# A change to a kernel

A Trainium2 kernel in raw Bass. Each change is traced through the code before it is run; then its result is given, and at the end why.

## The inputs

From the reference program:

~~~python
D_MODEL = 1024
BATCH = 1
SEQ = 512
DEPTH = 2
N_MEM = 256
XA_HEADS = 4
XA_HD = D_MODEL // XA_HEADS
W_A = D_MODEL
H_A = 8
HD_A = W_A // H_A
CONV_A = 4
C_RG = 8.0
W_B = D_MODEL // 2
POOL_WINDOWS = (2, 4, 8, 16)
G_B = len(POOL_WINDOWS)
HD_B = W_B // G_B
IN_AB = 2 * W_A + W_B
OUT_AB = W_A + W_B
CONV_C = 31
D_FF = 3 * D_MODEL
CONV_F = 3
EPS = 1e-6
N_EVEN = (DEPTH + 1) // 2
N_ODD = DEPTH // 2
DEPTH_2 = 1
GRID_W = 64
HEAD_DIM = 64
RWKV_HEADS = 8
RWKV_WIDTH = RWKV_HEADS * HEAD_DIM
DECAY_RANK = 64
ICLR_RANK = 64
GATE_RANK = 128
NA_HEADS = 8
NA_WIDTH = NA_HEADS * HEAD_DIM
NA_MAX_WIN_ROWS = 8
NA_WIN_COLS = 16
N_GROUPS = 4
EXPERTS_PER_GROUP = 8
N_EXPERTS = N_GROUPS * EXPERTS_PER_GROUP
D_EXPERT = 256
TOP_K_IN_GROUP = 2
RMS_EPS = 1e-6
GN_EPS = 64e-5
NEG_INF = -1e30
RWKV_COLS = 3 * RWKV_WIDTH + 2 * DECAY_RANK + 2 * ICLR_RANK + GATE_RANK
NA_COLS = 3 * NA_WIDTH
GATE_COLS = 2 * D_MODEL
IN_COLS = RWKV_COLS + NA_COLS + GATE_COLS
def setup_inputs(seed=0):
    out = dict(first_inputs(seed))
    for name, value in second_inputs(seed + 1).items():
        if name != "x":
            out[name + "_2"] = value
    return out
def setup_inputs(seed=0):
    import zlib
    import numpy as np
    out = dict(_drawn_inputs(seed))
    spreads = {}
    factors = {'a_gate_x_b': 4.694,
     'a_gate_a_b': 8.0,
     'c_b_pw1': 3.386,
     'c_ln_b': 3.149,
     'xa_norm': 4.07,
     'xa_mem_norm': 2.908,
     'lnx_g_2': 2.937,
     'lnx_b_2': 6.447,
     'q_gain_2': 8.0,
     'k_gain_2': 8.0,
     'rpb_2': 7.654,
     'b_gate_2': 8.0,
     'b_router_group_2': 46.943,
     'b_router_expert_2': 3.135}
    for name, (base, spread) in spreads.items():
        noise = np.random.default_rng([zlib.crc32(name.encode()), seed]).standard_normal(out[name].shape)
        drawn = base * np.exp(spread * noise) if base else spread * noise
        out[name] = __import__('jax').numpy.asarray(drawn.astype(out[name].dtype))
    for name, factor in factors.items():
        out[name] = (out[name] * factor).astype(out[name].dtype)
    return out
~~~

## The kernel

This version passes the check below. Parts that the changes do not touch are left out, as marked.

~~~python
import itertools
import math
from contextlib import ExitStack
import numpy as np
import concourse.bass as bass
from concourse import mybir
F32 = mybir.dt.float32
F32R = mybir.dt.float32r
U8 = mybir.dt.uint8
U32 = mybir.dt.uint32
ALU = mybir.AluOpType
ACT = mybir.ActivationFunctionType
AX_X = mybir.AxisListType.X
P = 128
D = 1024
S = 512
# ... lines 17 to 27 left out
GRID_W = 64
HEAD = 64
# ... lines 30 to 34 left out
CHUNK = 64
# ... lines 36 to 65 left out
    at, n = {}, 0
    for key, _, _ in _vector_names():
        at[key] = n
# ... lines 69 to 71 left out
        at[key] = n
        n += taps * width // P
    for key in ("q_gain", "k_gain"):
        at[key] = n
# ... lines 76 to 102 left out
SUMS = CHUNK + 1
def _window():
    col = np.arange(GRID_W)
# ... lines 106 to 146 left out
    same = (p[:, None] % QUARTER == np.arange(QUARTER)[None, :]).astype(np.float32)
    return np.concatenate([rows.reshape(P, -1), same], axis=1)
def _level_masks():
    t, s = np.arange(P)[:, None] % CHUNK, np.arange(CHUNK)[None, :]
    masks = []
    for l in range(LEVELS):
        half = 1 << l
        block = (t // (2 * half) == s // (2 * half)) & (t // half > s // half)
        masks += [block, (t // (2 * half) == s // (2 * half)) & (t // half < s // half)]
    return np.ascontiguousarray(np.stack(masks, axis=1).astype(np.float32))
def _places(arrays):
    at, n = {}, 0
    for k, v in arrays.items():
        at[k] = (n, v.shape[1])
# ... lines 161 to 166 left out
    def mark(self, *event):
        self.count += self.step
        assert self.value.get(event, self.count) == self.count, event
        self.value[event] = self.count
        return self.sem, self.step
    def at(self, *event):
        return self.sem, (self.value.get(event, self.step) if Line.counting else self.value[event])
    def now(self):
        return self.sem, self.count
# ... lines 176 to 181 left out
    def then_inc(self, *args):
        return self
    def wait_ge(self, *args):
        return self
def build(nc, stream, vectors, consts, rconsts, x_in, mem_in, gates_w, group_w, lora_w,
# ... lines 187 to 189 left out
    def line(name, step=1):
        lines.append(Line(stack.enter_context(nc.semaphore(name)), step))
# ... lines 192 to 195 left out
    def sb(ctx, name, shape, dt=F32):
        one = ctx.enter_context(nc.sbuf_tensor(name, shape, dt))
        over = math.prod(shape[1:]) * (1 if dt == U8 else 4) % 64
        if 0 < over <= 32:
            ctx.enter_context(nc.sbuf_tensor(f"fill{next(fill)}", [P, 8], F32))
        return one
# ... lines 202 to 207 left out
    col, n_vec = _columns()
    vec = sb(stack, "vec_sb", [P, n_vec])
    c_at, n_const = _places(_consts())
    cst = sb(stack, "const_sb", [P, n_const])
    bank = [stack.enter_context(nc.psum_tensor(f"bank{i}", [P, S], F32)) for i in range(8)]
# ... lines 213 to 215 left out
    def vcol(name, i=0):
        return vec[:, col[name] + i:col[name] + i + 1]
    plan = _plan()
    n_units = len(plan)
    mixers_at = plan.index(("o_na", 0))
# ... lines 221 to 291 left out
    PREP_STEPS, DIR_STEPS, TAIL_STEPS, NEXT_AT = 8, 22, 5, 16
# ... lines 293 to 299 left out
    with ExitStack() as ph:
# ... lines 301 to 336 left out
        for d in range(2):
            of_direction(d, "B", "K", "Bh", "Kh")
# ... lines 339 to 344 left out
        rw_up = sb(ph, "rw_lora_w", [P, 3, RW])
        rw_rkv0 = sb(ph, "rw_rkv0", [P, 3, S])
# ... lines 347 to 353 stand in the diff
    ring2 = open_ring(second_half, "_2")
    with ExitStack() as ph:
# ... lines 356 to 403 left out
    pe_kk, act_kk, dve_kk = line("pe_kk"), line("act_kk"), line("dve_kk")
    pe_rw = [line(f"pe_rwkv{d}") for d in range(2)]
# ... lines 406 to 430 left out
    def take_bank(T, name, freed_by, *event):
        b = bank_turn[0] % 7
        assert bank_of.get(name, b) == b, name
        bank_turn[0] += 1
        if bank_freed[b]:
            T.wait_ge(*bank_freed[b][0].at(*bank_freed[b][1]))
        bank_freed[b] = (freed_by, event)
        bank_of[name] = b
        return bank[b]
    def held(*name):
        return bank[bank_of[name]]
# ... lines 442 to 462 left out
    def dve_split(V, m):
        V.wait_ge(*w_hi.at(m))
        V.tensor_tensor(ring(m)["lo"][m % SLOTS][:, :], ring(m)["raw"][m % RAW][:, :],
                        ring(m)["hi"][m % SLOTS][:, :].bitcast(F32), ALU.subtract).then_inc(*w_lo.mark(m))
# ... lines 467 to 472 left out
    def matmul(T, out_ap, lhsT, rhs, first=True, last=True):
        return T.matmul(out_ap, lhsT, rhs, start=first, stop=last, skip_group_check=True)
# ... lines 475 to 478 left out
    def project(T, n, cols, c, acts, tiles, b, done, event, ready=None, width=S, rest=None, between=None):
# ... lines 480 to 492 left out
    def stt(V, out_ap, in0, scalar, in1, op0, op1):
        return V.scalar_tensor_tensor(out=out_ap, in0=in0, scalar=scalar, in1=in1, op0=op0, op1=op1)
    def ts(V, out_ap, a, s1, s2, op0, op1=None):
        return V.tensor_scalar(out_ap, a, s1, None, op0) if s2 is None else V.tensor_scalar(out_ap, a, s1, s2, op0, op1)
    NORMS = ["ab_norm", "xa_norm0", "f_norm0", "c_norm", "xa_norm1", "f_norm1", None, "norm1_g", "norm2_g"]
# ... lines 498 to 504 left out
    def act_norm_tile(A, i, j, x_ready, xg_free=None, square_free=None):
# ... lines 506 to 518 left out
        elif NORMS[i] is not None:
            if xg_free:
                A.wait_ge(*xg_free)
            A.activation(xg_of(i)[0][:, j, :], x[:, j, :], ACT.Identity,
                         scale=vcol(NORMS[i], j)).then_inc(*act_norm.mark(i, "hi", j))
# ... lines 524 to 590 left out
    def pe_out(T, units, cols, acts, tiles, done, tag, i=None, ready=None, opened=None, after=None, together=False):
# ... lines 592 to 607 left out
    def act_out(A, units, cols, added, tag, i, xg_free, square_free, beside=None, after=None, taken=0):
# ... lines 609 to 620 left out
    def dve_out(V, units, cols, done, added, tag, i=None, bias=None, beside=None, after=None, taken=0):
# ... lines 622 to 638 left out
        if i is not None and i not in (6, 8):
# ... lines 640 to 703 left out
    def pe_mixer(T):
# ... lines 705 to 762 left out
        pe_out(T, units_of("ab_out_a", 4), 2 * P, (ab_y_hi, ab_y_lo), range(KT), pe_ab, ("xa",), 1,
               ready=lambda k: dve_ab.at("y_lo", k), opened={j: range(4, KT) for j in range(ab_open)},
               after=pe_xa_begin)
    def act_decay(A):
        A.wait_ge(*dve_ab.at("s"))
        A.activation(decay_e, decay_s, ACT.Exp, scale=-1.0).then_inc(*act_ab.mark("decay_exp"))
    def act_mixer(A):
        def head(h):
# ... lines 771 to 774 left out
            A.activation(ab_xr[:, h % 2, :], ab_zr[:, h % 2, :], ACT.Identity, scale=ab_tap(h)(CONV_A - 1),
                         bias=vcol("a_conv_b", h)).then_inc(*act_ab.mark("xr", h))
# ... lines 777 to 867 left out
    def dve_mixer(V):
# ... lines 869 to 1033 left out
        dve_out(V, out_a, 2 * P, pe_ab, dve_ab, ("xa",), 1, beside=dve_memory,
                after=dve_xa_begin, taken=1)
# ... lines 1036 to 1043 left out
    def act_memory(A, u):
        m = xa[0]
        for k in (2 * u, 2 * u + 1):
            A.wait_ge(*dve_ab.at("y_lo", KT - 1))
            A.wait_ge(*mem_load[k % 2].at(k))
            A.activation(m["m_hi"][:, k, :], xa_mem[:, k % 2, :], ACT.Identity,
                         scale=vcol("xa_mem_norm0", k)).then_inc(*act_xa.mark(0, "m_hi", k))
# ... lines 1051 to 1091 left out
    def act_xa_begin(A):
        act_take(A, place[("wk0", 0)])
        A.wait_ge(*pe_xa.at("mem_sum"))
        A.activation(xa_m_rstd[:, :], held("mem_sum")[:, 0:N_MEM], ACT.Sqrt, scale=1.0 / D,
                     bias=const("eps")).then_inc(*act_xa.mark("m_root"))
# ... lines 1097 to 1191 left out
    def act_xa_stage(A, l):
# ... lines 1193 to 1196 left out
        for h in range(XA_HEADS):
            act_take(A, place[(f"wv{l}", h)])
            for pair in range(2):
# ... lines 1200 to 1204 left out
                for u in range(2):
                    A.activation(m["p"][:, pair, u, :], sc[:, u, :], ACT.Exp, scale=XA_HD ** -0.5,
                                 bias=st[:, 2 + u:3 + u], accum_out=st[:, 4 + u:5 + u]).then_inc(
# ... lines 1208 to 1302 left out
    def act_ffn(A, l):
        m, i = ffn[l], f_norm_before(l)
        for p in range(3):
            for j in range(KT):
# ... lines 1307 to 1309 left out
                A.activation(m["g"][:, s, :], m["z"][:, s, :], ACT.Identity, scale=f_tap(l, ch)(CONV_F - 1),
                             bias=vcol(f"f_dw_b{l}", ch)).then_inc(*act_f.mark(l, "g", ch))
# ... lines 1312 to 1415 left out
    def act_conformer(A):
# ... lines 1417 to 1419 left out
        for k in range(KT):
            A.activation(xa[1]["m_hi"][:, k, :], c_mem[:, k, :], ACT.Identity,
                         scale=vcol("xa_mem_norm1", k)).then_inc(*act_xa.mark(1, "m_hi", k))
        for j in range(KT):
# ... lines 1424 to 1430 left out
            A.activation(c_h[:, j, :], c_t1[:, i, :], ACT.Identity, scale=c_tap(j)(CONV_C - 1),
                         bias=vcol("c_dw_b", j)).then_inc(*act_c.mark("last_tap", j))
# ... lines 1433 to 1648 left out
    def act_second(A, first):
# ... lines 1650 to 1664 left out
        def qk_root(t, c):
# ... lines 1666 to 1668 left out
            A.activation(root[:, :], held("qk_sum", t, c)[:, :], ACT.Sqrt, scale=1.0 / HEAD,
                         bias=const("eps")).then_inc(*act_p.mark("qk_root", t, c))
# ... lines 1671 to 1678 left out
        for m in range(2 * KT):
# ... lines 1680 to 1683 left out
            i = P_GATE + m
            A.wait_ge(*dve_p.at("logit", m))
# ... lines 1686 to 1692 stand in the diff
        V.wait_ge(*normed(7))
        V.tensor_tensor(p_mu0[:, :], vec[:, col["mu_prev"]:col["mu_prev"] + 15],
                        vec[:, col["mu_next"]:col["mu_next"] + 15], ALU.add).then_inc(*dve_p.mark("mu"))
        V.wait_ge(*dve_p.now())
        ts(V, p_mu0[:, :], p_mu0[:, :], -1.0, 1.0, ALU.mult, ALU.add).then_inc(*dve_p.mark("mu0"))
        ts(V, p_gain8[:, :], vcol("q_gain"), HEAD ** -0.5, None, ALU.mult).then_inc(*dve_p.mark("gain8"))
# ... lines 1699 to 1742 left out
        for m in range(2 * KT):
# ... lines 1744 to 1751 left out
                *dve_p.mark("logit", m))
            if m == FIRST_AT:
# ... lines 1754 to 1761 stand in the diff
                V.wait_ge(*dve_kk.now())
            beside_gate(m, first)
# ... lines 1764 to 1767 left out
            if next(g, "done") == "done":
                active.remove(g)
# ... lines 1770 to 1775 stand in the diff
            if begun < 4 and step == begun * NEXT_AT:
                running.append((begun, quarter(begun)))
                begun += 1
            advance(others)
            for t, parts in list(running):
# ... lines 1781 to 1787 stand in the diff
            step += 1
    def steps(n):
        for step in range(n):
            yield
# ... lines 1792 to 1808 left out
    def part_of(b, w):
        return b[:, :].rearrange("p (i w c) -> p w i c", w=2, c=HEAD)[:, w]
    def half_rows(e):
        return slice(e * CHUNK, (e + 1) * CHUNK)
    def repeated(ap, n):
# ... lines 1814 to 1819 stand in the diff
        return b[:, :].rearrange("p (t c) -> p t c", t=4)
    def by_chunk(ap):
        return ap.rearrange("p (c t) -> p c t", t=CHUNK)
    def by_sums(ap):
        return ap.rearrange("p (c t) -> p c t", t=SUMS)
    def even_odd(ap):
        return ap.rearrange("p (i e) j -> p e i j", e=2)
    rw_masks_f32 = x[:, 3:5, :].rearrange("p a b -> p (a b)")[:, 0:2 * LEVELS * HEAD]
    temp_x = x[:, 3:8, :].rearrange("p a b -> p (a b)")
# ... lines 1829 to 1834 stand in the diff
    chunk_order = [list(range(8)), list(range(8))[::-1]]
    def rkv_of(t):
# ... lines 1837 to 1859 left out
    def sp_before_combine(Y):
# ... lines 1861 to 1869 left out
        for d in range(2):
            Y.wait_ge(*pe_rw[d].at("UW", 3, 1))
        sp_load_unit(Y, mixers_at + 1)
        Y.wait_ge(*ya_store.at(2))
        Y.dma_start(x[:, 3:6, :], y_spill[0, :, 0:3, :]).then_inc(*y_reload[0].mark("y"))
    def sp_first(Y):
        Y.dma_start(rw_c[:, :], rconsts).then_inc(*rw_const_load.mark("constants"))
        Y.wait_ge(*x_spilled[1].at("x"))
        Y.dma_start(rw_masks_f32, level_masks.rearrange("p m c -> p (m c)")).then_inc(*rw_const_load.mark("masks"))
        Y.dma_start(rw_up[:, :, :], lora_w).then_inc(*rw_const_load.mark("up"))
# ... lines 1880 to 1883 left out
            Y.wait_ge(*p_store[(P_QK + c) % STAGES].at(P_QK + c))
            Y.dma_start(na_qk[:, c, :], p_spill[12 + 4 * c]).then_inc(*na_qk_load[c].mark(0))
# ... lines 1886 to 1892 stand in the diff
                    Y.wait_ge(*dve_tail.at("bonus", t))
                    sp_load_rkv(Y, t + 3)
                yield
            if t < 3:
                Y.wait_ge(*dve_tail.at("y", t))
                Y.dma_start(y_spill[0, :, t, :], rw_tail[:, 0, :]).then_inc(*ya_store.mark(t))
            if t == 2:
                sp_before_combine(Y)
# ... lines 1901 to 1939 left out
        for half in range(2):
# ... lines 1941 to 1955 left out
    def pe_parts(T):
# ... lines 1957 to 1972 left out
        def key(t):
# ... lines 1974 to 1985 left out
            b = take_bank(T, ("kk_inv", t), dve_kk, "kk", t)
            T.wait_ge(*dve_kk.at("inv", t))
            mm = spread(T, b, kk_inv)
            mm.then_inc(*pe_kk.mark("inv", t))
        def direction(t, d):
            done, by_act, by_dve = pe_rw[d], act_rw[d], dve_rw[d]
            one, rw_tokV = rw[d], rw_tokV2[:, t % 2]
            R, A_, AR, MT = r_of(d, t), a_of(d), ar_of(d, t), one["MT2"][:, t % 2]
            B, K, Bh, Kh = [one[m][:, :] for m in ("B", "K", "Bh", "Kh")]
            XT = one["XT2"][:, t % 2]
            yield from steps(1 + d)
            for m, (name, low) in enumerate((("lw", wl), ("a", al))):
# ... lines 1998 to 2004 stand in the diff
                mm = T.transpose(b[:, i * P:(i + 1) * P], A_[:, i * P:(i + 1) * P], const("ident"))
            mm.then_inc(*done.mark("At", t))
            def pair_products(name, lhs, freed):
                b = [take_bank(T, (name, t, d, q), by_dve, freed, t, q) for q in range(2)]
# ... lines 2009 to 2046 left out
            for l in range(1, LEVELS):
# ... lines 2048 to 2068 left out
                for n in range(8):
                    for e in range(2):
                        if l < LEVELS - 1:
                            mx = block_product(b_x, n, e, 1 - e, XT, one["U"])
                        mm = block_product(b, n, e, e, one["U"], XT)
                if l < LEVELS - 1:
                    mx.then_inc(*done.mark("X", t, l))
                mm.then_inc(*done.mark("XT", t, l))
                yield
            T.wait_ge(*by_dve.at("XT", t, LEVELS - 1))
            T.wait_ge(*by_act.at("G", t))
            for par in range(2):
                b = take_bank(T, ("UW", t, d, par), by_act, "UW", t, par)
                for i in range(4):
                    for e in range(2):
                        mm = matmul(T, b[half_rows(e), i * P:(i + 1) * P], XT[half_rows(e), block_at(par, e, i), :],
                                    one["GA"][half_rows(e), par, i, :])
                mm.then_inc(*done.mark("UW", t, par))
# ... lines 2087 to 2093 stand in the diff
            corners = [(par, e, half_rows(par), half_rows(e)) for par in range(2) for e in range(2)]
            for i in range(4):
                o = slice(i * HEAD, (i + 1) * HEAD)
                for par, e, hc, rows in corners:
                    at, n = 2 * i + par, 8 + block_at(par, e, i)
                    matmul(T, two_of(b_mz[e], hc, i), UW[rows, par, i, HEAD:P], TB[rows, at:n + 1:n - at, :])
                for par, e, hc, rows in corners:
                    matmul(T, b_n[e][hc, o], tokB[rows, i, hc], UW[rows, par, i, 0:HEAD], True, False)
                for par, e, hc, rows in corners:
                    mm = matmul(T, b_n[e][hc, o], tokK[rows, i, hc], rw_tokV[rows, i, hc], False, True)
            mm.then_inc(*done.mark("MN", t))
# ... lines 2105 to 2107 left out
            def y_within(q):
                T.wait_ge(*by_dve.at("Lrk", t, q))
                for i in range(4):
                    at = [(q ^ e, half_rows(q ^ e), half_rows(e), half_rows(2 * i + e)) for e in range(2)]
                    for par, hc, rows, o in at:
                        matmul(T, bank[7][hc, o], UW[rows, par, i, 0:HEAD], TB[rows, 8 + 4 * q + i, :],
                               not opened and q == 0 and i == 0, False)
                    for par, hc, rows, o in at:
                        mm = matmul(T, bank[7][hc, o], rw_tokV[rows, i, hc], one["Lrk"][rows, 4 * q + i, :], False, False)
                return mm
            y_within(0)
            order = chunk_order[d]
            for step in range(7):
                yield
                b = take_bank(T, ("S", t, d, step), by_dve, "S", t, step)
                c = order[step]
                T.wait_ge(*by_dve.at("S", t, step - 1))
                for par in range(2):
                    hc = slice(par * HEAD, (par + 1) * HEAD)
                    mm = matmul(T, b[hc, 0:HEAD], MT[hc, c, :], one["S"][hc, c, :])
                mm.then_inc(*done.mark("S", t, step))
                if step == 1:
                    y_within(1).then_inc(*done.mark("within", t))
                if t == 3 and d == 1:
                    mix_ahead(2)
            yield
            T.wait_ge(*by_dve.at("S", t, 6))
            for c in range(8):
                for par in range(2):
                    hc = slice(par * HEAD, (par + 1) * HEAD)
# ... lines 2138 to 2140 left out
        def tail(t):
            yield
            if t == 3:
                mix_ahead(2)
            b = take_bank(T, ("tail_sum", t), dve_tail, "centred", t)
            T.wait_ge(*act_tail.at("y", t))
            matmul(T, b[:, :], const("head_ones"), rw_tail[:, 0, :]).then_inc(*pe_tail.mark("sum", t))
            b = take_bank(T, ("tail_bonus", t), dve_tail, "bonus", t)
            T.wait_ge(*dve_tail.at("rk", t))
            matmul(T, b[:, :], const("head_ones"), rw_ksum[:, t % 2, :]).then_inc(*pe_tail.mark("bonus", t))
            yield
            if t == 3:
                mix_ahead(2)
            b = take_bank(T, ("tail_var", t), act_tail, "root", t)
            T.wait_ge(*act_tail.at("square", t))
            mm = head_sums(T, b, rw_tail[:, 1, :])
            mm.then_inc(*pe_tail.mark("var", t))
            yield
            if t == 3:
                mix_ahead(4)
            b = take_bank(T, ("tail_inv", t), dve_tail, "normed", t)
            T.wait_ge(*dve_tail.at("inv", t))
            mm = spread(T, b, tail_inv)
            mm.then_inc(*pe_tail.mark("inv", t))
            if t < 3:
                yield from steps(2)
            b = take_bank(T, ("tail_gate", t), dve_tail, "y", t)
            matmul(T, b[:, :], rw_up[:, 2, t * P:(t + 1) * P], gl).then_inc(*pe_tail.mark("gate", t))
# ... lines 2169 to 2214 left out
    def act_parts(A):
# ... lines 2216 to 2223 left out
        def key(t):
# ... lines 2225 to 2228 left out
            A.activation(kk_root, held("kk", t)[:, 0:8], ACT.Sqrt, scale=1.0, bias=const("kk_eps")).then_inc(
                *act_kk.mark("root", t))
            A.wait_ge(*pe_kk.at("tokV", t))
            if t >= 2:
                for d in range(2):
                    A.wait_ge(*pe_rw[d].at("y", t - 2))
            A.activation(rw_tokV2[:, t % 2], quad(held("tokV", t)), ACT.Copy).then_inc(*act_kk.mark("tokV", t))
        def direction(t, d):
            done, by_pe, by_dve = act_rw[d], pe_rw[d], dve_rw[d]
            one = rw[d]
            yield from steps(1 + d)
            t0, t1, sums = by_sums(rw_lw[d])[:, :, 1:SUMS], square[:, d, :], by_sums(rw_sums[d])
            w0, a0 = (("w0_f", "a0_f"), ("w0_b", "a0_b"))[d]
            dR, dA = (sums[:, :, 1:SUMS], sums[:, :, 0:CHUNK]) if d == 0 else (rw_rest[:, :, 0:CHUNK], rw_rest[:, :, 1:SUMS])
# ... lines 2243 to 2251 stand in the diff
                act_identities(t, d)
            yield
            A.wait_ge(*by_dve.at("cumulative" if d == 0 else "rest", t))
            if t:
                A.wait_ge(*pool_rw[d].at("MT", t - 1))
                A.wait_ge(*by_pe.at("KA", t - 1, 1))
            if t >= 2:
                A.wait_ge(*by_pe.at("y", t - 2))
            A.activation(one["DC"][:, :], sums[:, :, CHUNK], ACT.Exp, scale=DECAY).then_inc(*done.mark("DC", t))
            A.activation(by_chunk(r_of(d, t)), dR, ACT.Exp, scale=DECAY).then_inc(*done.mark("R", t))
# ... lines 2262 to 2268 stand in the diff
            A.wait_ge(*by_pe.at("At", t))
            if t:
                A.wait_ge(*by_pe.at("UW", t - 1, 1))
            for par in range(2):
                A.activation(one["GA"][:, par, :, HEAD:P], quad(held("At", t, d))[:, :, par * HEAD:(par + 1) * HEAD],
                             ACT.Copy).then_inc(*done.mark("At", t, par))
            for q in range(2):
                A.wait_ge(*by_dve.at("XT0", t, q))
                for e in range(2):
                    A.activation(one["LT"][half_rows(1 - e), fours(q), :],
                                 part_of(held("BA", t, d, q), (t + 1) % 2)[half_rows(e)], ACT.Copy).then_inc(
# ... lines 2280 to 2282 left out
            A.wait_ge(*by_pe.at("G", t))
            A.activation(one["GA"][:, :, :, 0:HEAD], held("G", t, d)[:, :].rearrange("p (a t c) -> p a t c", a=2, t=4),
# ... lines 2285 to 2291 stand in the diff
                    A.wait_ge(*by_pe.at(name, t))
                    if t:
                        A.wait_ge(*by_pe.at("MN", t - 1))
                    else:
                        wait_stored(A)
                    A.activation(tok_b(d) if l == 3 else one["tokK"][:, :, :], quad(held(name, t, d)), ACT.Copy).then_inc(
                        *done.mark(name, t))
                yield
            for par in range(2):
                A.wait_ge(*by_pe.at("UW", t, par))
                if t:
                    A.wait_ge(*by_pe.at("y", t - 1))
                A.activation(one["UW"][:, par, :, :], quad(held("UW", t, d, par)), ACT.Copy).then_inc(
                    *done.mark("UW", t, par))
# ... lines 2306 to 2311 stand in the diff
                        A.wait_ge(*dve_na.at("out", 7))
                        A.wait_ge(*y_reload[1].at("y"))
                        for k in range(4):
                            act_y_hi(A, 1, k)
                        act_split(A, mixers_at + 1)
# ... lines 2317 to 2319 left out
        def tail(t):
            if t:
                A.wait_ge(*ya_store.at(t - 1))
            A.wait_ge(*pe_rw[1].at("y", t))
            A.activation(rw_tail[:, 0, :], bank[7][:, :], ACT.Copy).then_inc(*act_tail.mark("y", t))
            if t == 3:
                act_copy_na(A, 3)
            yield
            A.wait_ge(*dve_tail.at("centred", t))
            A.activation(rw_tail[:, 1, :], rw_tail[:, 0, :], ACT.Square).then_inc(*act_tail.mark("square", t))
            yield
            A.wait_ge(*pe_tail.at("var", t))
            A.activation(tail_root, held("tail_var", t)[:, 0:8], ACT.Sqrt, scale=1.0 / HEAD,
                         bias=const("gn_eps")).then_inc(*act_tail.mark("root", t))
            if t == 3:
                A.wait_ge(*y_reload[0].at("y"))
                for k in range(3):
                    act_y_hi(A, 0, k)
            for step in range(TAIL_STEPS - 2):
                yield
# ... lines 2340 to 2376 left out
    def dve_parts(V):
        def quarter(t):
            return [key(t)] + [direction(t, d) for d in range(2)]
        def key(t):
# ... lines 2381 to 2388 left out
            V.tensor_tensor(rw_kk[:, :], rw_kk[:, :], held("kk_inv", t)[:, :], ALU.mult).then_inc(
                *dve_kk.mark("kk", t))
        def direction(t, d):
            done, by_pe, by_act = dve_rw[d], pe_rw[d], act_rw[d]
            one = rw[d]
            r_, k_, v_ = rkv_of(t)
            kk = rw_kk[:, :]
            R, A_, MT = r_of(d, t), a_of(d), one["MT2"][:, t % 2]
            B, K, Bh, Kh = [one[m][:, :] for m in ("B", "K", "Bh", "Kh")]
            N_, St = one["N"], one["S"]
            XT = one["XT2"][:, t % 2]
            t0, t1, sums = rw_lw[d], square[:, d, :], by_sums(rw_sums[d])
# ... lines 2401 to 2406 stand in the diff
                *done.mark("cumulative", t))
            yield
            V.wait_ge(*by_act.at("a", t))
# ... lines 2410 to 2416 stand in the diff
                V.wait_ge(*done.at("cumulative", t))
                V.tensor_tensor(rw_rest, sums[:, :, CHUNK:SUMS].to_broadcast([P, 8, SUMS]), sums, ALU.subtract).then_inc(
# ... lines 2419 to 2425 stand in the diff
            V.wait_ge(*by_act.at("R", t))
            V.tensor_tensor(R, R, r_, ALU.mult).then_inc(*done.mark("R", t))
            V.wait_ge(*by_act.at("A", t))
            stt(V, A_, A_, -1.0, kk, ALU.mult, ALU.mult).then_inc(*done.mark("A", t))
# ... lines 2430 to 2437 stand in the diff
                V.copy_predicated(XT[:, fours(q), :], repeated(rw_masks[:, up, :], 4),
                                  part_of(held("BA", t, d, q), (t + 1) % 2)).then_inc(*done.mark("XT0", t, q))
            for q in range(2):
                V.wait_ge(*by_pe.at("AB", t, q))
                V.copy_predicated(one["X"][:, fours(q), :], repeated(rw_masks[:, low, :], 4),
                                  blocks(held("AB", t, d, q), 4)).then_inc(*done.mark("X0", t, q))
            if t == 0:
                wait_stored(V)
            else:
                V.wait_ge(*by_pe.at("within", t - 1))
            V.wait_ge(*by_act.at("LT", t, 1, 1))
            for q in range(2):
                V.tensor_tensor(low_rb(d)[:, fours(q), :], part_of(held("BA", t, d, q), t % 2),
                                repeated(rconst(f"incl{up}"), 4), ALU.mult).then_inc(*done.mark("Lrb", t, q))
            yield
            for q in range(2):
                V.wait_ge(*by_pe.at("KA", t, q))
                V.tensor_tensor(one["U"][:, fours(q), :], part_of(held("KA", t, d, q), (t + 1) % 2),
                                repeated(rconst(f"strict{up}"), 4), ALU.mult).then_inc(*done.mark("lak", t, q))
            for q in range(2):
                V.tensor_tensor(one["Lrk"][:, fours(q), :], part_of(held("KA", t, d, q), t % 2),
                                repeated(rconst(f"incl{up}"), 4), ALU.mult).then_inc(*done.mark("Lrk", t, q))
            yield
            for l in range(1, LEVELS):
# ... lines 2462 to 2472 stand in the diff
                dve_split(V, mixers_at)
            V.wait_ge(*by_pe.at("MN", t))
            V.wait_ge(*pool_rw[d].at("MT", t))
# ... lines 2476 to 2482 stand in the diff
            order = chunk_order[d]
            if t:
                V.wait_ge(*by_pe.at("y", t - 1))
            V.memset(St[:, order[0], :], 0.0).then_inc(*done.mark("S", t, -1))
            if t == 3 and d == 0:
                for k in range(2):
                    dve_y_lo(V, 1, k)
            for step in range(7):
                yield
# ... lines 2492 to 2498 stand in the diff
                    dve_y_lo(V, 1, 2 + step)
            yield
        def tail(t):
            r_, _, v_ = rkv_of(t)
            yt, ksum = rw_tail[:, 0, :], rw_ksum[:, t % 2, :]
            V.wait_ge(*pool_rw[1].at("ksum", t))
            stt(V, ksum, ksum, vcol("r_k", t), r_, ALU.mult, ALU.mult).then_inc(*dve_tail.mark("rk", t))
            if t == 3:
                for d in range(2):
                    V.wait_ge(*pe_rw[d].at("within", t))
                dve_split(V, mixers_at + 1)
            yield
            V.wait_ge(*pe_tail.at("sum", t))
            stt(V, yt, held("tail_sum", t)[:, :], -1.0 / HEAD, yt, ALU.mult, ALU.add).then_inc(
                *dve_tail.mark("centred", t))
            V.wait_ge(*pe_tail.at("bonus", t))
            V.tensor_tensor(ksum, held("tail_bonus", t)[:, :], v_, ALU.mult).then_inc(*dve_tail.mark("bonus", t))
            V.wait_ge(*dve_tail.now())
            ts(V, ksum, ksum, vcol("lnx_b", t), None, ALU.add).then_inc(*dve_tail.mark("shifted", t))
            yield
            V.wait_ge(*act_tail.at("root", t))
            V.reciprocal(tail_inv, tail_root).then_inc(*dve_tail.mark("inv", t))
            yield
            V.wait_ge(*pe_tail.at("inv", t))
            V.tensor_tensor(yt, yt, held("tail_inv", t)[:, :], ALU.mult).then_inc(*dve_tail.mark("normed", t))
            V.wait_ge(*dve_tail.now())
            stt(V, yt, yt, vcol("lnx_g", t), ksum, ALU.mult, ALU.add).then_inc(*dve_tail.mark("scaled", t))
            if t < 3:
                yield from steps(2)
            V.wait_ge(*pe_tail.at("gate", t))
            V.wait_ge(*dve_tail.now())
            V.tensor_tensor(yt, yt, held("tail_gate", t)[:, :], ALU.mult).then_inc(*dve_tail.mark("y", t))
# ... lines 2531 to 2562 left out
    def pool_parts(G):
        def quarter(t):
            return [direction(t, d) for d in range(2)]
        def pool_decays(t, d):
            one = rw[d]
            G.wait_ge(*act_rw[d].at("DC", t))
            if t >= 2:
                G.wait_ge(*pe_rw[d].at("y", t - 2))
            G.tensor_tensor(one["MT2"][:, t % 2], rconst("ident2").unsqueeze(1).to_broadcast([P, 8, HEAD]),
                            one["DC"][:, :].unsqueeze(2).to_broadcast([P, 8, HEAD]), ALU.mult).then_inc(
                *pool_rw[d].mark("MT", t))
        def direction(t, d):
            done, by_act, by_dve = pool_rw[d], act_rw[d], dve_rw[d]
            one = rw[d]
            Bh, Kh, ksum = one["Bh"][:, :], one["Kh"][:, :], rw_ksum[:, t % 2, :]
            whole = one["DC"][:, :].unsqueeze(2).to_broadcast([P, 8, CHUNK])
            yield from steps(PREP_STEPS)
            if d == 1:
                for one_d in range(2):
                    G.wait_ge(*dve_rw[one_d].at("K", t))
# ... lines 2583 to 2589 stand in the diff
                G.wait_ge(*pool_rw[1].at("ksum", t))
            G.tensor_tensor(by_chunk(Kh), by_chunk(one["K"][:, :]), whole, ALU.mult).then_inc(*done.mark("tokK", t))
            G.wait_ge(*by_dve.at("B", t))
            G.tensor_tensor(by_chunk(Bh), by_chunk(one["B"][:, :]), whole, ALU.mult).then_inc(*done.mark("tokB", t))
# ... lines 2594 to 2598 left out
            yield from steps(DIR_STEPS - 3)
        def tail(t):
            for step in range(TAIL_STEPS):
                yield
# ... lines 2603 to 2619 left out
        for one in mixing_na:
            pass
        for half in range(2):
# ... lines 2623 to 2661 left out
        for half in range(2):
# ... lines 2663 to 2675 left out
        for half in range(2):
# ... lines 2677 to 2752 left out
        row = (3 * e + u) * P
# ... lines 2754 to 2802 left out
        for half in range(2):
# ... lines 2804 to 2811 left out
        for half in range(2):
# ... lines 2813 to 2833 left out
        for half in range(2):
# ... lines 2835 to 2888 left out
    def act_rows_of_tile(A, j):
        A.wait_ge(*pe_e.at("rows", j))
        A.wait_ge(*dve_e.at("col"))
        for t in range(4):
            A.activation(row_of(t, slice(j * P, (j + 1) * P)), held("rows", j)[:, t * P:(t + 1) * P], ACT.Copy,
                         scale=e_rcol[:, t:t + 1]).then_inc(*act_e.mark("row", j, t))
# ... lines 2895 to 2980 left out
        for c, one in enumerate((r_one1, r_one2)):
# ... lines 2982 to 2985 left out
        V.tensor_tensor(r_both.rearrange("p e t -> p t e"), r_choice[0], r_choice[1], ALU.add).then_inc(*dve_e.mark("both"))
# ... lines 2987 to 3062 left out
            V.tensor_tensor(e_w_index[:, :, u], r_owner, econst("row")[:, u:u + 1].to_broadcast([P, SPARE]),
                            ALU.add).then_inc(*dve_e.mark("w_index", u))
# ... lines 3065 to 3157 left out
    def tensor_program(T):
# ... lines 3159 to 3165 left out
        quarter, tail, attention, mixing_na = pe_parts(T)
# ... lines 3167 to 3171 left out
    def scalar_program(A):
# ... lines 3173 to 3181 left out
        quarter, tail, attention = act_parts(A)
# ... lines 3183 to 3187 left out
    def vector_program(V):
# ... lines 3189 to 3197 left out
        quarter, tail, attention = dve_parts(V)
# ... lines 3199 to 3203 left out
    def gpsimd_program(G):
# ... lines 3205 to 3212 left out
        quarter, tail, attention = pool_parts(G)
# ... lines 3214 to 3234 left out
        for one in lines:
# ... lines 3236 to 3265 left out
        up = inp["f_w_up"][l]
# ... lines 3267 to 3310 left out
    bias = np.stack([rpb[:, :, 63 - q:127 - q] for q in range(GRID_W)], axis=2)
    bias = np.where(_window(), bias, -1e30).astype(np.float32)
# ... lines 3313 to 3345 left out
~~~

## The check

Each version is built for the chip and then run in the instruction-level simulator with its race detector on. The run must end, and the outputs must be finite and agree with the reference within bounds. A version can fail by a data race, a semaphore race, a deadlock, NaN or inf, wrong values, a read of memory that it has not written, or a refusal by the build. The simulator fills memory that was never written with NaN and refuses most reads of bytes that still belong to an earlier tile. The race detector takes semaphore waits and drains, with what follows from them, as order. Queue order serves between TensorE's matmuls and transposes, except in the row-tile case below; on another engine it does not order a compute instruction's write after an earlier compute instruction's read, whatever the distance. It also counts as data races, when nothing orders them, two engines on one PSUM bank and 32-partition quadrant, reads included; two matmuls from different row tiles of one tiling mode into one bank and quadrant; and two Pool instructions in which different Q7 cores both read or both write the same 16 partitions, the cores being counted from each operand's start partition. A wait on an engine's compute instruction covers its earlier compute instructions. Most reads of SBUF or PSUM bytes last written under another tensor's name are refused, padding included.

## Change 1, to the kernel above

~~~diff
--- before.py
+++ after.py
@@ -347,7 +347,7 @@
         rw_c = sb(ph, "rw_constants", [P, n_rc])
         rw_masks = sb(ph, "rw_level_masks", [P, 2 * LEVELS, HEAD], U8)
         na_qk = sb(ph, "na_qk", [P, 2, S])
-        rw_omka = sb(ph, "rw_omka", [P, 4])
+        rw_half = sb(ph, "rw_half", [P, 24])
         for d in range(2):
             of_direction(d, "DC")
     second_half = ExitStack()
@@ -1686,7 +1686,7 @@
             A.activation(p_stage[:, i % STAGES, :], p_stage[:, i % STAGES, :], ACT.Sigmoid,
                          bias=vcol("b_gate", m)).then_inc(*act_p.mark("out", i))
             if m == FIRST_AT:
-                A.wait_ge(*dve_kk.at("masks"))
+                A.wait_ge(*dve_kk.at("before", 1))
                 A.wait_ge(*dve_p.at("out", P_QK + 2 * 4 - 1))
             beside_gate(m, first)
     def dve_second(V, first):
@@ -1754,8 +1754,13 @@
                 V.wait_ge(*rw_const_load.at("up"))
                 V.tensor_copy(rw_masks[:, :, :].rearrange("p m c -> p (m c)"), rw_masks_f32).then_inc(
                     *dve_kk.mark("masks"))
-                ts(V, rw_omka[:, :], vec[:, col["k_a"]:col["k_a"] + 4], -1.0, 1.0, ALU.mult, ALU.add).then_inc(
-                    *dve_kk.mark("omka"))
+                for name, at in half_at.items():
+                    ts(V, rw_half[:, at:at + 4], vec[:, col[name]:col[name] + 4], 0.5, None, ALU.mult).then_inc(
+                        *dve_kk.mark("half", name))
+                ts(V, half_ka, vec[:, col["k_a"]:col["k_a"] + 4], 0.5, None, ALU.mult).then_inc(
+                    *dve_kk.mark("half k_a"))
+                ts(V, one_less_half_ka, vec[:, col["k_a"]:col["k_a"] + 4], -0.5, 1.0, ALU.mult, ALU.add).then_inc(
+                    *dve_kk.mark("one less half k_a"))
                 V.wait_ge(*dve_kk.at("masks"))
                 for d in range(2):
                     V.memset(by_sums(rw_lw[d])[:, :, 0], 0.0).then_inc(*dve_kk.mark("before", d))
@@ -1770,6 +1775,9 @@
     def beside_gate(m, first):
         if FIRST_AT <= m < FIRST_AT + PREP_STEPS:
             advance(first)
+    def after(n, parts):
+        yield from steps(n)
+        yield from parts
     def side_by_side(quarter, tail, attention, first):
         heads, others, running, begun, step = [attention()], [], [(0, first)], 1, PREP_STEPS
         while heads or others or running:
@@ -1781,7 +1789,7 @@
                 advance(parts)
                 if not parts:
                     running.remove((t, parts))
-                    others.append(tail(t))
+                    others.append(after(1 if t < 3 else 0, tail(t)))
                     advance(others[-1:])
             if step * 8 % 10 < 8:
                 advance(heads)
@@ -1814,6 +1822,11 @@
         return ap.unsqueeze(1).to_broadcast([P, n, HEAD])
     def blocks(b, n):
         return b[:, 0:n * HEAD].rearrange("p (n c) -> p n c", c=HEAD)
+    def kept(ap, l, e):
+        return ap.rearrange("p n (b e c) -> p n b e c", e=2, c=1 << l)[:, :, :, e, :]
+    def kept_mask(l, which):
+        of = rw_masks[:, 2 * l + which, :].rearrange("p (b e c) -> p b e c", e=2, c=1 << l)[:, :, which, :]
+        return of.unsqueeze(1).to_broadcast([P, 8, HEAD >> (l + 1), 1 << l])
     def fours(q):
         return slice(4 * q, 4 * q + 4)
     def quad(b):
@@ -1829,6 +1842,8 @@
     rw_lw, rw_sums = [[temp_x[:, 8 * SUMS * i:8 * SUMS * (i + 1)] for i in of] for of in ((0, 3), (1, 2))]
     rw_rest = by_sums(rw_key[:, :, :].rearrange("p a b -> p (a b)")[:, 0:8 * SUMS])
     DECAY = -float(np.exp(-0.5))
+    half_at = {"w0_f": 0, "w0_b": 4, "a0_f": 8, "a0_b": 12}
+    half_ka, one_less_half_ka = [rw_half[:, 16 + 4 * i:20 + 4 * i] for i in range(2)]
     kk_root, kk_inv, tail_root, tail_inv = [rw_key[:, 1, 64 + 8 * i:72 + 8 * i] for i in range(4)]
     wl, al, gl = x[:, 0, :], x[:, 1, :], x[:, 2, :]
     up_low = [(1, 0), (0, 1)]
@@ -1886,7 +1901,7 @@
     def sp_mixers(Y):
         Y.wait_ge(*pe_p.at("logit", 2 * KT - 1))
         def quarter(t):
-            return [steps(PREP_STEPS + DIR_STEPS) for d in range(2)]
+            return [steps(PREP_STEPS + DIR_STEPS + d) for d in range(2)]
         def tail(t):
             for step in range(TAIL_STEPS):
                 if step == 4 and t + 3 < 4:
@@ -1998,7 +2013,7 @@
                 b = take_bank(T, (name, t, d), by_act, name, t)
                 matmul(T, b[:, :], rw_up[half_rows(d), m, t * P:(t + 1) * P], low[half_rows(d), :]).then_inc(
                     *done.mark(name, t))
-            yield from steps(PREP_STEPS - 1 - d)
+            yield from steps(PREP_STEPS - 1)
             b = take_bank(T, ("At", t, d), by_act, "At", t, 1)
             T.wait_ge(*by_dve.at("A", t))
             for i in range(4):
@@ -2087,7 +2102,7 @@
             yield
             T.wait_ge(*by_act.at("UW", t, 1))
             b_mz = [take_bank(T, ("MZ", t, d, e), by_dve, "Z", t, e) for e in range(2)]
-            b_n = [take_bank(T, ("N", t, d, e), by_dve, "N", t, e) for e in range(2)]
+            b_n = [take_bank(T, ("N", t, d, e), by_act, "N", t, e) for e in range(2)]
             UW, TB, tokB, tokK = one["UW"], one["TB"], tok_b(d), one["tokK"]
             for q in range(2):
                 T.wait_ge(*by_dve.at("Lrb", t, q))
@@ -2243,9 +2258,11 @@
             A.wait_ge(*by_pe.at("lw", t))
             if t:
                 A.wait_ge(*by_dve.at("kka", t - 1))
-            A.activation(t0, by_chunk(held("lw", t, d)[:, :]), ACT.Sigmoid, bias=vcol(w0, t)).then_inc(*done.mark("lw", t))
+            A.activation(t0, by_chunk(held("lw", t, d)[:, :]), ACT.Tanh, bias=rw_half[:, half_at[w0] + t:half_at[w0] + t + 1],
+                         scale=0.5).then_inc(*done.mark("lw", t))
             A.wait_ge(*by_pe.at("a", t))
-            A.activation(t1, held("a", t, d)[:, :], ACT.Sigmoid, bias=vcol(a0, t)).then_inc(*done.mark("a", t))
+            A.activation(t1, held("a", t, d)[:, :], ACT.Tanh, bias=rw_half[:, half_at[a0] + t:half_at[a0] + t + 1],
+                         scale=0.5).then_inc(*done.mark("a", t))
             yield from steps(3)
             if t:
                 A.wait_ge(*pe_rw[d].at("U", t - 1, LEVELS - 1))
@@ -2262,7 +2279,7 @@
             A.activation(by_chunk(a_of(d)), dA, ACT.Exp, scale=DECAY).then_inc(*done.mark("A", t))
             A.activation(by_chunk(one["B"][:, :]), dR, ACT.Exp, scale=-DECAY).then_inc(*done.mark("B", t))
             yield
-            yield from steps(PREP_STEPS - 6 - d)
+            yield from steps(PREP_STEPS - 6)
             if t == 0:
                 A.wait_ge(*pe_p.at("logit", 2 * KT - 1))
                 act_identities(t, d)
@@ -2285,7 +2302,7 @@
                          ACT.Copy).then_inc(*done.mark("G", t))
             for l in range(1, LEVELS):
                 A.wait_ge(*by_pe.at("U", t, l))
-                A.activation(one["U"][:, :, :], blocks(held("U", t, d, l), 8), ACT.Copy).then_inc(*done.mark("U", t, l))
+                A.activation(kept(one["U"][:, :, :], l, d), kept(blocks(held("U", t, d, l), 8), l, d), ACT.Copy).then_inc(*done.mark("U", t, l))
                 yield
                 if l == 3 or l == 4:
                     name = ("tokB", "tokK")[l - 3]
@@ -2306,6 +2323,12 @@
             if t == 3 and d == 1:
                 act_split(A, mixers_at)
             yield
+            A.wait_ge(*by_pe.at("MN", t))
+            if t:
+                A.wait_ge(*by_dve.at("S", t - 1, 6))
+            for e in range(2):
+                A.activation(even_odd(one["N"][:, :, :])[:, e], blocks(held("N", t, d, e), 4), ACT.Copy).then_inc(
+                    *done.mark("N", t, e))
             for step in range(8):
                 if t == 3 and d == 1:
                     if step == 0:
@@ -2401,6 +2424,9 @@
             up, low = up_low[d]
             yield from steps(2 + d)
             V.wait_ge(*by_act.at("lw", t))
+            lw = by_sums(t0)[:, :, 1:SUMS]
+            ts(V, lw, lw, 0.5, 0.5, ALU.mult, ALU.add).then_inc(*done.mark("lw", t))
+            V.wait_ge(*done.now())
             if t:
                 V.wait_ge(*by_act.at("B", t - 1))
             V.tensor_tensor_scan(rw_sums[d], rconst("reset"), t0, 0.0, ALU.mult, ALU.add).then_inc(
@@ -2410,7 +2436,7 @@
             if t:
                 V.wait_ge(*by_pe.at("tokK", t - 1))
                 V.wait_ge(*pool_rw[d].at("tokB", t - 1))
-            ts(V, Kh, t1, vcol("k_a", t), rw_omka[:, t:t + 1], ALU.mult, ALU.add).then_inc(*done.mark("kd0", t))
+            ts(V, Kh, t1, half_ka[:, t:t + 1], one_less_half_ka[:, t:t + 1], ALU.mult, ALU.add).then_inc(*done.mark("kd0", t))
             V.wait_ge(*done.now())
             V.tensor_tensor(Kh, Kh, k_, ALU.mult).then_inc(*done.mark("kd", t))
             if d == 1:
@@ -2419,7 +2445,7 @@
                     *done.mark("rest", t))
             yield
             V.wait_ge(*dve_kk.at("kk", t))
-            V.tensor_tensor(Bh, kk, t1, ALU.mult).then_inc(*done.mark("kka", t))
+            stt(V, Bh, t1, 1.0, kk, ALU.add, ALU.mult).then_inc(*done.mark("kka", t))
             yield
             for m in (0, 2):
                 V.wait_ge(*rkv_load[t % 3][m].at(t))
@@ -2430,8 +2456,8 @@
             yield
             V.wait_ge(*by_act.at("B", t))
             V.tensor_tensor(K, B, Kh, ALU.mult).then_inc(*done.mark("K", t))
-            V.tensor_tensor(B, B, Bh, ALU.mult).then_inc(*done.mark("B", t))
-            yield from steps(PREP_STEPS - 6 - d)
+            stt(V, B, B, 0.5, Bh, ALU.mult, ALU.mult).then_inc(*done.mark("B", t))
+            yield from steps(PREP_STEPS - 6)
             for q in range(2):
                 V.wait_ge(*by_pe.at("BA", t, q))
                 V.wait_ge(*by_act.at("XT", t))
@@ -2462,11 +2488,11 @@
                 yield
                 if l < LEVELS - 1:
                     V.wait_ge(*by_pe.at("X", t, l))
-                    V.copy_predicated(one["X"][:, :, :], repeated(rw_masks[:, 2 * l + low, :], 8),
-                                      blocks(held("X", t, d, l), 8)).then_inc(*done.mark("X", t, l))
+                    V.copy_predicated(kept(one["X"][:, :, :], l, low), kept_mask(l, low),
+                                      kept(blocks(held("X", t, d, l), 8), l, low)).then_inc(*done.mark("X", t, l))
                 V.wait_ge(*by_pe.at("XT", t, l))
-                V.copy_predicated(XT[:, :, :], repeated(rw_masks[:, 2 * l + up, :], 8),
-                                  blocks(held("XT", t, d, l), 8)).then_inc(*done.mark("XT", t, l))
+                V.copy_predicated(kept(XT[:, :, :], l, up), kept_mask(l, up),
+                                  kept(blocks(held("XT", t, d, l), 8), l, up)).then_inc(*done.mark("XT", t, l))
                 yield
             yield
             if t == 3 and d == 0:
@@ -2476,7 +2502,6 @@
             for e in range(2):
                 V.tensor_tensor(even_odd(MT[:, :, :])[:, e], even_odd(MT[:, :, :])[:, e],
                                 part_of(held("MZ", t, d, e), 0), ALU.add).then_inc(*done.mark("MT", t, e))
-                V.tensor_copy(even_odd(N_[:, :, :])[:, e], blocks(held("N", t, d, e), 4)).then_inc(*done.mark("N", t, e))
             for e in range(2):
                 chunks = R.rearrange("p (i e c) -> p e i c", e=2, c=CHUNK)[:, e]
                 V.tensor_tensor(chunks, chunks, part_of(held("MZ", t, d, e), 1), ALU.add).then_inc(*done.mark("Z", t, e))
@@ -2492,7 +2517,7 @@
                 c, c_next = order[step], order[step + 1]
                 V.wait_ge(*by_pe.at("S", t, step))
                 if step == 0:
-                    V.wait_ge(*done.at("N", t, 1))
+                    V.wait_ge(*by_act.at("N", t, 1))
                 V.tensor_tensor(St[:, c_next, :], held("S", t, d, step)[:, 0:HEAD], N_[:, c, :], ALU.add).then_inc(
                     *done.mark("S", t, step))
                 if t == 3 and d == 1 and step < 2:
@@ -2583,7 +2608,7 @@
                 if t >= 2:
                     G.wait_ge(*dve_tail.at("scaled", t - 2))
                 G.tensor_tensor(ksum, rw[0]["Kh"][:, :], Kh, ALU.add).then_inc(*done.mark("ksum", t))
-            yield
+            yield from steps(1 + d)
             G.wait_ge(*by_act.at("DC", t))
             G.wait_ge(*by_dve.at("K", t))
             if d == 0:
~~~

### Trace

1. The hunks, in order.
- `rw_omka [P,4]` becomes `rw_half [P,24]` (SBUF, 80 bytes more).
- `act_second` waits on `dve_kk` "before",1 instead of "masks".
- The vector engine fills `rw_half`: four halved biases, `half_ka`, `one_less_half_ka`.
- `after` is new; tails with t < 3 start one step later.
- `kept` and `kept_mask` are new views; the `half_at` columns are new.
- The SP quarter is longer by `d` steps. In PE, ACT and DVE the `- d` leaves the `PREP_STEPS` pauses; Pool pauses `1 + d`.
- The banks `b_n` are freed by ACT. ACT now copies N, and DVE no longer does.
- Sigmoid becomes Tanh; DVE rescales `lw`; `kd0`, `kka` and `B` are adapted.
- U, X and XT copies are cut to half the columns.
- DVE's S step 0 waits on ACT's N.

2. Arithmetic of the Tanh form. sigmoid(z) = 0.5·tanh(z/2) + 0.5. ACT applies `scale=0.5` with a halved bias, so its argument is z/2. `lw` becomes 0.5·t + 0.5. `kd0` is 0.5·ka·t + 1 − 0.5·ka, which equals 1 − ka + ka·a. `kka` is (t+1)·kk, and the 0.5 enters in `stt(V, B, B, 0.5, Bh, ...)`. The values match.

3. Who writes `rw_half` before its first read? The six `ts` calls fill columns 0:16, 16:20 and 20:24, all 24. ACT waits for "before",1, a later mark on the same line. DVE waits `dve_kk.now()` before `beside_gate`. Both orders close. 96 bytes leave 32 modulo 64, so `sb` adds its 32-byte fill.

4. In-place `lw`. DVE waits for ACT's "lw", rewrites columns 1:SUMS only, then waits `done.now()` before the scan. Column 0 of each chunk keeps its memset zero. ACT's next write of `t0` waits for "kka", t−1, which lies after the scan. This closes.

5. Half-column copies. For d=0, (up, low) = (1, 0): U keeps e=0, X keeps e=0, XT keeps e=1. Column j of the X product depends on column j of U, so e=0 is enough. The XT product takes its rows from U's columns; the mask at 2l+1 admits rows with e=0 only. For d=1, U keeps e=1, X keeps e=1, and XT's mask at 2l admits rows with e=1. At l=1 the shape is [P,8,16,2]; at l=5 it is [P,8,1,32]; the mask broadcasts to the same. The other columns of U still hold "lak", written whole by both `fours(q)`, so nothing is unwritten. Three free dimensions match the three-dimensional operand patterns. This closes.

6. N on ACT. ACT waits for PE's "MN" and for DVE's "S", t−1, 6, the last reader of the old N. DVE's step 0 waits for ACT's "N", t, 1, which covers e=0 as well. `b_n` is released by `by_act` "N", which ACT marks. This closes.

7. Deadlock by the new order? Counting yields from the printed parts, MN falls in segment 21+d, UW in 20+d. At t=3 DVE's d=0 segment 21 splits the weight of `mixers_at` and needs ACT's `act_split`, now in the same global step through d=1. ACT first waits MN(3,0), which needs nothing of DVE's segment 21, then UW(3,1), which needs XT(3,1,5) from DVE's earlier step. No cycle appears. ACT's tail of t starts at 16t + 31, so its copy of `bank[7]` comes before quarter t+1's y_within at its segment 21. Pool's ksum for t waits for "scaled", t−2, about five steps earlier. Pool's d=1 write of Kh comes a step after d=0's wait on "ksum". These close, as far as the lines are printed.

8. PE and `bank[7]`. Both directions accumulate there. In `y_within(q)`, e gives operand rows `half_rows(e)` and output `half_rows(q ^ e)`. With q=0, rows 0–63 write partitions 0–63 and rows 64–127 write 64–127. With q=1 the halves cross: rows 0–63 write 64–127, rows 64–127 write 0–63. So a q=0 call and a q=1 call write the same bank and quadrants from different row tiles. Queue order does not serve there. The Trainium skill's PSUM page says the same: different row tiles may not access one bank together, and software must synchronise them.

9. What ordered them before? MN and `y_within(0)` of both directions fell in one step, say 21: d=0's call, then d=1's call. Step 22 issued "S" step 0 for each. In step 23 d=0 ran `T.wait_ge(*by_dve.at("S", t, step - 1))` with step=1. That DVE add had waited for PE's S(t,0) of d=0, issued after d=1's `y_within(0)`. The wait therefore covered it.

10. And after? `yield from steps(1 + d)` stays, while the later pause is `PREP_STEPS - 1` for both. Direction 1 now trails by one step to its end.
- Step 21: d=0 issues MN and `y_within(0)`.
- Step 22: d=0 issues S(t,0); then d=1 issues MN and `y_within(0)`.
- Step 23: d=0 waits for DVE's S(t,0), issues S(t,1), then `y_within(1)`.

DVE's S(t,0) of d=0 depends on PE's S(t,0), which now precedes d=1's `y_within(0)` in the queue. Completion of the earlier matmul says nothing of the later ones.

11. Does another wait of PE close the pair? `T.wait_ge(*by_dve.at("Lrk", t, q))` is far older. `take_bank` for d=0's S(t,1) looks seven takes back. In step 22 there are one S bank and d=1's four MN banks, plus any attention takes. Reaching an MN bank gives "Z" or "N", which wait for MN, marked before `y_within(0)`. The tail of t−1 has issued its printed matmuls by then, and t=0 has no such tail. Quarter t+1 is in segment 6, inside the `PREP_STEPS - 1` pause. The attention part advances after d=1 in step 22; its body is left out, so a covering wait there is not shown.

12. Other cross-direction pairs. d=1's `y_within(1)` in step 24 follows a wait on its own S(t,0), issued in step 23 after d=0's part. Against d=0's `y_within(1)` it has the same tiles. The final y of d=0 comes about six steps later, behind further S waits. Only d=1's q=0 against d=0's q=1 is open, for every t.

13. Weighing. The arithmetic, the new buffer and the N hand-over hold. The stagger leaves two groups of matmuls from different row tiles into bank 7, partitions 0–63 and 64–127, with no printed wait between them, first at t=0. A data race on PSUM is the forecast; the remaining doubt lies in the left-out attention lines.

Verdict before the run: it fails with a data race (chance of passing: 13 in 100).

### Result

The version failed with a data race.

~~~text
PsumBankConflict: PSUM bank conflict (core 0): PE WRITE(bank7) and the earlier PE WRITE(bank7) both use PSUM bank 7, partitions 64-95, and nothing orders them: the earlier instruction is PE instruction #8707 and engine PE is only synchronized with PE instructions through #8643. PSUM collision: two Tensor Engine matmuls from different row tiles (stationary operands at SBUF partitions 64 and 0, tiling mode 64x64) write the same PSUM bank quadrant (partitions 64-127 and 64-127) without ordering. The PE array runs different row tiles of one tiling mode concurrently; on trn2 this is NRT error 1004 (PSUM_COLLISION) at 4 or more fp32 columns per matmul and silently wrong sums at 1-2 columns.
Prior Instruction I-9951 :  PE Matmult out=[dt.float32@bank7_set+33216:[[512, 64], [1, 64]]] in=[dt.float32@rw_Lrk1_set+32960:[[512, 64], [1, 64]], dt.float32@rw_tok_V_set+65984:[[1024, 64], [1, 64]]] start_tensor_calc=False stop_tensor_calc=False tile_size=(64, 64) tile_position=(64, 64) 
Current Instruction I-9967 :  PE Matmult wait:S[dve_rwkv0]>=19 out=[dt.float32@bank7_set+32768:[[512, 64], [1, 64]]] in=[dt.float32@rw_TB0_set+768:[[1024, 64], [1, 64]], dt.float32@rw_UW0_set+512:[[1024, 64], [1, 64]]] start_tensor_calc=False stop_tensor_calc=False tile_size=(64, 64) tile_position=(0, 64) 
~~~

## Trying a fix

Trace steps 8 to 11 found this. I-9951 is the last matmul of direction 1's `y_within(0)`, rows 64-127; I-9967 opens direction 0's `y_within(1)`, rows 0-63. Its wait `dve_rwkv0>=19` leaves PE known through #8643, short of #8707. The unequal pauses call for a later covering wait.

~~~diff
--- before.py
+++ after.py
@@ -2142,5 +2142,5 @@
                     mm = matmul(T, b[hc, 0:HEAD], MT[hc, c, :], one["S"][hc, c, :])
                 mm.then_inc(*done.mark("S", t, step))
-                if step == 1:
+                if step == 2 - d:
                     y_within(1).then_inc(*done.mark("within", t))
                 if t == 3 and d == 1:
~~~

Direction 0 now runs `y_within(1)` in step 24, behind its wait on DVE's S(t,1). That add waited for PE's S(t,1) of step 23, queued after direction 1's `y_within(0)` of step 22. Direction 1 keeps its own covered place. DVE's next quarter asks for "within" in step 24 too, after S(t,2), so no cycle appears. Left-out waits and a later fault that the first one hid remain the risk. Chance of passing: 83 in 100.

The patched version passed the check.

The run confirms the order and, for the simulator, that no later fault was hidden; the patched version was not run on a chip. The patch cures the fault: it adds no wait, but puts direction 0's `y_within(1)` behind one that the loop already has. It gives up that group's earlier place, so direction 0's "within" comes a step later, and it still rests on a stagger of one step. No other printed place needs mending.

## Why change 1 failed

The rule is in the check's text and the PSUM page: two matmuls from different row tiles of one tiling mode may not write one bank and quadrant unordered. Before the change `PREP_STEPS - 1 - d` aligned both directions, so direction 0's wait on DVE's "S" step 0 covered direction 1's `y_within(0)`. A chip is at risk too wherever the two overlap in time: the page measures error 1004 at 4 or more columns, and these write 64.

The trace in hindsight. The forecast was right, by the true cause; steps 8 to 10 decided it and hold. By the code, step 5's remark that the other columns of U still hold "lak" is exact only at l=1: later some of them hold an earlier level's U, though all are written, so its conclusion stands. Step 7's start of the tail at 16t + 31 can hold only for t < 3, since `after` adds no step at t = 3; no quarter follows there, so that conclusion stands too. Step 11 left attention's body open; the message settles that nothing covered the pair. Step 7 rested partly on left-out lines, and the failure cut the first run short of t=3. The patched version keeps those lines and ran to the end, so step 7's "No cycle appears" agrees with that run, as do the values of step 2 and the hand-overs of steps 3 to 6. It keeps the stagger and closes the one pair that step 12 left open.

To carry over. When a change shifts one of two interleaved TensorE streams that write one PSUM bank and quadrant, list the row tile of each matmul group. For each pair of groups from different row tiles of one tiling mode on one quadrant, find a wait or drain before the later group that leads back to the earlier group's last matmul or a later TensorE matmul or transpose; a wait that covered the pair only through the old issue order may no longer do so.
